# Transformer layer with windowed attention, top-k attention and gated feed-forward

A Trainium2 kernel in raw Bass, and a series of changes to it. Each change is traced through the code, then its result is given.

The kernel normalises 2048 tokens and 16 meta tokens, projects them, prepares keys, runs a windowed and a top-k attention branch, and ends with mixing and a gated feed-forward part. Each phase is a block in which every engine runs its own stream, mostly in `Fori` loops over 128-row tiles or 512-token groups. Projection and feed-forward products split each fp32 operand into a high and a low part and add three matmuls in PSUM. In the attention phase the PSUM tensors `big` and `turn` are rings of two, while `misc` is a single tensor used four times per tile. Semaphores counted per tile or group order the engines, and drains order dependent steps within one engine.

## The inputs

The reference program's inputs, by name, type and shape:

~~~text
x: float32 [1, 2048, 1024]
meta_tokens: float32 [16, 1024]
ln0_g: float32 [1024]
ln0_b: float32 [1024]
w_in: float32 [1, 1024, 4040]
b_gate: float32 [1, 2048]
kv_norm_g: float32 [1, 128]
w_uk: float32 [1, 8, 128, 64]
w_uv: float32 [1, 8, 128, 64]
k_idx_g: float32 [1, 64]
k_idx_b: float32 [1, 64]
sinks: float32 [1, 8]
w_o_a: float32 [1, 512, 1024]
w_o_b: float32 [1, 512, 1024]
w_out: float32 [1, 1024, 1024]
ln1_g: float32 [1, 1024]
ln1_b: float32 [1, 1024]
w_ff_gate: float32 [1, 1024, 2816]
w_ff_up: float32 [1, 1024, 2816]
w_ff_down: float32 [1, 2816, 1024]
ln2_g: float32 [1, 1024]
ln2_b: float32 [1, 1024]
~~~

## The kernel

This version passes the check below. Parts that the changes do not touch are left out, as marked.

~~~python
from contextlib import ExitStack
import concourse.bass as bass
from concourse import mybir
ALU = mybir.AluOpType
ACT = mybir.ActivationFunctionType
AX = mybir.AxisListType.X
F32 = mybir.dt.float32
F32R = mybir.dt.float32r
I32 = mybir.dt.int32
P = 128
D = 1024
KT = D // P
SEQ = 2048
META = 16
L = SEQ + META
CHUNK = 64
HEADS = 8
DH = 64
TOPK = 256
DFF = 2816
FT = DFF // P
GROUP = 512
NG = SEQ // GROUP
TPG = GROUP // P
ALPHA = 2.0 ** 0.25
PAD = CHUNK
LP = L + PAD
BIG = 1e37
MARK = -3e38
R_QA, R_KA, R_VA, R_QB, R_CB, R_QI, R_KI, R_WI, R_GATE = 0, 512, 640, 768, 1280, 1408, 1920, 1984, 2048
SPLIT_CHUNKS = 16
GATE_COL = 1992
WIN = 2 * CHUNK + CHUNK
WA = META + WIN
WH = WA // 2
def f32(ap):
    return ap.bitcast(F32)
class Scope(ExitStack):
    def __init__(self, nc, tag):
        super().__init__()
        self.nc, self.tag = nc, tag
    def sb(self, name, shape, dt=F32):
        return self.enter_context(self.nc.sbuf_tensor(f"{self.tag}_{name}", shape, dt))
    def ps(self, name, shape):
        return self.enter_context(self.nc.psum_tensor(f"{self.tag}_{name}", shape, F32))
    def sem(self, name):
        return self.enter_context(self.nc.semaphore(f"{self.tag}_{name}"))
    def sems(self, name, n=2):
        return [self.sem(f"{name}{i}") for i in range(n)]
def matmul3(pe, out, lhs_hi, lhs_lo, rhs_hi, rhs_lo, start, stop):
    pe.matmul(out, lhs_lo, rhs_hi, start=start, stop=False)
    pe.matmul(out, lhs_hi, rhs_hi, start=False, stop=False)
    return pe.matmul(out, lhs_hi, rhs_lo, start=False, stop=stop)
# ... lines 54 to 86 left out
                def _(sp):
                    sp.dma_start(gain[:, :], ln0_g.rearrange("(a d) -> a d", a=1).to_broadcast([P, D])).then_inc(gb_loaded, 16)
                    sp.dma_start(shift[:, :], ln0_b.rearrange("(a d) -> a d", a=1).to_broadcast([P, D])).then_inc(gb_loaded, 16)
                    def load(u, k, n, r):
                        sp.wait_ge(x_free[u], k)
                        src = meta_tokens if r is None else x[0, bass.ds(r, P), :]
                        sp.dma_start(xt[u][0:n, :], src).then_inc(x_loaded[u], 16)
                    tiles(sp, load)
                    sp.wait_ge(zero_ready, 1)
                    sp.dma_start(proj[R_KA:R_KA + P, 0:PAD], zeros[:, :]).then_inc(zero_stored, 16)
                    for half_cols in range(2):
                        sp.dma_start(v_nat[0:PAD, half_cols * 64:half_cols * 64 + 64], zeros[0:PAD, :]).then_inc(zero_stored, 16)
                    sp.wait_ge(zero_stored, 48)
                @block.gpsimd
                def _(pool):
                    make_identity(nc, pool, ident, id_ready)
                    pool.memset(half[:, :], -0.5)
                    pool.memset(zeros[:, :], 0.0).then_inc(zero_ready, 1)
                    pool.drain()
                    def inverse_root(u, k, n, r):
                        pool.wait_ge(var_ready[u], k + 1)
                        pool.tensor_tensor(rstd[u][0:n, :], var_eps[u][0:n, :], half[0:n, :], ALU.pow).then_inc(rstd_ready[u], 1)
                    tiles(pool, inverse_root)
# ... lines 110 to 146 left out
                def _(pe):
                    pe.wait_ge(id_ready, 1)
                    def turn(u, k, n, r):
                        pe.wait_ge(h_ready[u], k + 1)
                        pe.wait_ge(turned_free[u], k)
                        for c in range(KT):
                            last = pe.transpose(turned[u][:, c, 0:n], hb[u][0:n, c * P:c * P + P], ident[0:n, 0:n])
                        last.then_inc(turned_ready[u], 1)
                    tiles(pe, turn)
                @block.scalar
                def _(act):
                    def high_part(u, k, n, r):
                        act.wait_ge(h_ready[u], k + 1)
                        dst = h0[0:META, :] if r is None else h0[bass.ds(r + META, P), :]
                        act.dma_start(dst, hb[u][0:n, :]).then_inc(h_stored[u], 16)
                        act.wait_ge(turned_ready[u], k + 1)
                        col = 0 if r is None else r + META
                        act.activation(h_hi[:, :, bass.ds(col, n)], turned[u][:, :, 0:n], ACT.Copy).then_inc(hi_ready[u], 1)
                    tiles(act, high_part)
                    act.wait_ge(h_stored[0], 16 * 9)
                    act.wait_ge(h_stored[1], 16 * 8)
# ... lines 168 to 210 left out
                def loaded(eng, u, k, gates):
                    eng.wait_ge(w_loaded[u], 32 * (k + 1) - 16 * half_plain if gates else 16 * (k + 1))
                @block.gpsimd
                def _(pool):
                    with pool.Fori(0, half_all) as k:
                        for u in range(2):
                            pool.wait_ge(hi_ready[u], k + 1)
                            pool.tensor_tensor(w_lo[u][:, :, :], raw[u][:, :, :], f32(w_hi[u][:, :, :]), ALU.subtract).then_inc(lo_ready[u], 1)
# ... lines 219 to 256 left out
                def _(dve):
                    with dve.Fori(0, half_plain) as k:
                        for u in range(2):
                            dve.wait_ge(stored[u], 16 * k)
                            for g in (0, 2):
                                dve.wait_ge(acc_ready[g], 2 * k + u + 1)
                                dve.tensor_copy(row[u][:, META + g * GROUP:META + (g + 1) * GROUP], acc[g][:, :]).then_inc(acc_free[g], 1)
                            dve.wait_ge(w_free[u], k + 1)
                            dve.tensor_copy(row[u][:, 0:META], acc_meta[u][:, 0:META]).then_inc(acc_free[NG], 1)
                @block.tensor
                def _(pe):
                    with pe.Fori(0, half_all) as k:
                        for u in range(2):
                            pe.wait_ge(hi_ready[u], k + 1)
                            pe.wait_ge(lo_ready[u], k + 1)
                            for g in range(NG + 1):
                                pe.wait_ge(acc_free[g], 2 * k + u)
                                out = acc[g][:, :] if g < NG else acc_meta[u][:, 0:META]
                                c0, c1 = (META + g * GROUP, META + (g + 1) * GROUP) if g < NG else (0, META)
                                for c in range(KT):
                                    last = matmul3(pe, out, w_hi[u][:, c, :], w_lo[u][:, c, :], h_hi[:, c, c0:c1],
                                                   h_lo[:, c, c0:c1], c == 0, c == KT - 1)
                                last.then_inc(acc_ready[g] if g < NG else w_free[u], 1)
# ... lines 280 to 310 left out
            def _(sp):
                sp.dma_start(cg[:, :], kv_norm_g.to_broadcast([P, P])).then_inc(g_loaded, 16)
                sp.dma_start(kg[:, :], k_idx_g.to_broadcast([P, DH])).then_inc(g_loaded, 16)
                sp.dma_start(kb[:, :], k_idx_b.to_broadcast([P, DH])).then_inc(g_loaded, 16)
                def load(u, k, n, j):
                    sp.wait_ge(nat_ready[u], k)
                    for dst, row, rows in ((cin, R_CB, P), (kin, R_KI, DH), (vin, R_VA, P)):
                        sp.dma_start(dst[u][0:rows, 0:n], proj[row:row + rows, bass.ds(j + PAD, n)]).then_inc(loaded[u], 16)
                tiles(sp, load)
            @block.gpsimd
            def _(pool):
                pool.memset(half[:, :], -0.5)
                make_identity(nc, pool, ident, const_ready)
                pool.drain()
                def step(u, k, n, j):
                    pool.wait_ge(var_ready[u], k + 1)
                    pool.tensor_tensor(rstd[u][0:n, :], var_eps[u][0:n, :], half[0:n, :], ALU.pow).then_inc(rstd_ready[u], 1)
                    pool.wait_ge(norm_ready[u], k + 1)
                    pool.tensor_copy(c_nat[0:n, bass.ds(j, P)], cn[u][0:n, :]).then_inc(copied[u], 1)
                tiles(pool, step)
            @block.tensor
            def _(pe):
                pe.wait_ge(const_ready, 1)
                def step(u, k, n, j):
                    pe.wait_ge(loaded[u], 48 * (k + 1))
                    pe.wait_ge(norm_ready[u], k)
                    pe.transpose(nat[u][0:n, 0:P], cin[u][:, 0:n], ident[:, :])
                    pe.transpose(nat_k[u][0:n, 0:DH], kin[u][:, 0:n], ident[0:DH, 0:DH])
                    pe.transpose(nat[u][0:n, P:2 * P], vin[u][:, 0:n], ident[:, :]).then_inc(nat_ready[u], 1)
                    pe.wait_ge(norm_ready[u], k + 1)
                    pe.wait_ge(lo_ready[u], k)
                    pe.transpose(back[u][:, 0:n], cn[u][0:n, :], ident[0:n, 0:n])
                    pe.transpose(back[u][:, P:P + n], kn[u][0:n, :, :].rearrange("p a d -> p (a d)"), ident[0:n, 0:n]).then_inc(back_ready[u], 1)
                tiles(pe, step)
# ... lines 345 to 386 left out
def attention(nc, proj, v_nat, w_uk, w_uv, sinks, attn, keys):
    c_nat, c_hi, c_lo, ki_hi, ki_lo = keys
    with Scope(nc, "at") as s:
# ... lines 390 to 437 left out
        big_ready, big_free = s.sems("big_ready"), s.sems("big_free")
        turn_ready, turn_free = s.sems("turn_ready"), s.sems("turn_free")
        pt_ready, pt_free = s.sems("pt_ready"), s.sems("pt_free")
        rel_ready, rel_free = s.sems("rel_ready"), s.sems("rel_free")
        misc_ready, misc_free = s.sem("misc_ready"), s.sem("misc_free")
        relm_ready, ql_hi_ready, ql_lo_ready = s.sem("relm_ready"), s.sem("ql_hi_ready"), s.sem("ql_lo_ready")
        stats_a, exp_a, rden_ready = s.sem("stats_a"), s.sem("exp_a"), s.sem("rden_ready")
        u_ready, p_ready, u_free = s.sem("u_ready"), s.sem("p_ready"), s.sems("u_free")
        ctx_ready, ctx_free = s.sem("ctx_ready"), s.sem("ctx_free")
        logits_seen = s.sem("logits_seen")
        o_ready, attn_stored = s.sem("o_ready"), s.sem("attn_stored")
        class Group:
            def __init__(self, g):
                self.g = g
                self.real = GROUP * (g + 1)
                self.width = META + self.real
                self.blocks = [(b, min(1024, self.real - b)) for b in range(0, self.real, 1024)]
                self.key_tiles = [(a, min(P, self.width - a)) for a in range(0, self.width, P)]
                self.key_fours = [self.key_tiles[a:a + 4] for a in range(0, len(self.key_tiles), 4)]
                nb, nf = len(self.blocks), len(self.key_fours)
                self.per_tile = {"big": 1 + HEADS * nb, "rel": HEADS * nb // 2,
                                 "turn": (2 + 4 + 1 + HEADS * nf + 1) // 2, "pt": (4 + HEADS * nf) // 2}
                self.at_start = {r: sum(Group(e).per_tile[r] * TPG for e in range(g)) for r in self.per_tile}
            def use(self, ring, t, n):
                return n % 2, self.at_start[ring] + (t - TPG * self.g) * self.per_tile[ring] + n // 2
        groups = [Group(g) for g in range(NG)]
        MISC_IDX, MISC_OA, MISC_META, MISC_OB = 0, 1, 2, 3
        def of_parity(tile, n):
            return tile[:, :, :].rearrange("p (j e) q -> p j e q", e=2)[:, :, n, :]
        def for_tiles(eng, body):
            for grp in groups:
                with eng.Fori(TPG * grp.g, TPG * grp.g + TPG) as t:
                    body(grp, t)
        with nc.Block() as block:
            @block.sync
            def _(sp):
# ... lines 474 to 476 left out
                for half in range(2):
                    sp.dma_start(k_win[half * DH:half * DH + DH, :, 0:META],
                                 proj[R_KA:R_KA + P, PAD:PAD + META].rearrange("(k d) c -> d k c", d=DH)).then_inc(w_loaded, 16)
                sp.dma_start(v_win[0:META, 0, :], v_nat[PAD:PAD + META, :]).then_inc(w_loaded, 16)
                def load(grp, t):
# ... lines 482 to 485 left out
                    win = bass.ds(w0, WIN)
                    sp.dma_start(qi[0:DH, :, :], proj[R_QI:R_QI + 512, cols].rearrange("(h d) c -> d h c", d=DH)).then_inc(q_loaded, 16)
                    sp.dma_start(qi[DH:P, :, :], proj[R_QI:R_QI + 512, cols].rearrange("(h d) c -> d h c", d=DH)).then_inc(q_loaded, 16)
                    sp.dma_start(qa[:, :, :], proj[R_QA:R_QA + 512, cols].rearrange("(j p) c -> p j c", p=P)).then_inc(q_loaded, 16)
                    sp.dma_start(qb[:, :, :], proj[R_QB:R_QB + 512, cols].rearrange("(j p) c -> p j c", p=P)).then_inc(q_loaded, 16)
                    sp.dma_start(wi[:, :], proj[R_WI:R_WI + HEADS, cols]).then_inc(q_loaded, 16)
                    for half in range(2):
                        sp.dma_start(k_win[half * DH:half * DH + DH, :, META:WA],
                                     proj[R_KA:R_KA + P, win].rearrange("(k d) c -> d k c", d=DH)).then_inc(q_loaded, 16)
                    sp.dma_start(v_win[META:WH, 0, :], v_nat[bass.ds(w0, WH - META), :]).then_inc(q_loaded, 16)
                    sp.dma_start(v_win[:, 1, :], v_nat[bass.ds(w0 + (WH - META), WH), :]).then_inc(q_loaded, 16)
# ... lines 497 to 499 left out
            def _(pool):
# ... lines 501 to 515 left out
                pool.iota(ints[:, 0:WIN], pattern=[[-1, WIN]], base=CHUNK, channel_multiplier=1).then_inc(iota_ready, 1)
                pool.drain()
                pool.wait_ge(const_ready, 1)
                def body(grp, t):
                    w = grp.width
                    pool.wait_ge(q_loaded, 16 * q_dmas * (t + 1))
                    scale = pair_scale[:, :].rearrange("p (j a) -> p j a", a=1).to_broadcast([P, HEADS // 2, P])
                    pool.tensor_tensor(qa_s[:, :, :], qa[:, :, :], scale, ALU.mult).then_inc(q_scaled, 1)
                    pool.tensor_tensor(qb_s[:, :, :], qb[:, :, :], scale, ALU.mult).then_inc(q_scaled, 1)
                    pool.drain()
                    pool.wait_ge(qi_hi, t + 1)
                    pool.tensor_tensor(qi_2[DH:P, :, :], qi[DH:P, :, :], f32(qi_2[DH:P, :, :]), ALU.subtract).then_inc(qi_lo, 1)
                    pool.drain()
                    pool.wait_ge(dist_ready, t + 1)
                    pool.tensor_tensor(dist[:, 0:w], dist[:, 0:w], hidden[:, 0:w], ALU.add).then_inc(dist_full, 1)
                    pool.wait_ge(exp_a, t + 1)
                    pool.tensor_tensor(rden_a[:, :], den_a[:, :], sink_e[:, :], ALU.add)
                    pool.drain()
                    pool.tensor_tensor(rden_a[:, :], rden_a[:, :], minus_one[:, :], ALU.pow).then_inc(rden_ready, 1)
                    pool.wait_ge(p_ready, HEADS * (t + 1))
# ... lines 536 to 538 left out
            def _(pe):
# ... lines 540 to 546 left out
                def body(grp, t):
# ... lines 548 to 553 left out
                        pe.wait_ge(big_free[u], k)
                        for h in range(4 * n, 4 * n + 4):
                            r = slice(h % 2 * DH, h % 2 * DH + DH)
                            at = h % 2 * 512 + h // 2 % 2 * 256
                            last = pe.matmul(big[u][:, at:at + WA], qa_s[r, h // 2, :], k_win[r, n, :],
                                             start=True, stop=True)
                        last.then_inc(big_ready[u], 1)
                    pe.wait_ge(misc_free, 4 * t)
                    pe.wait_ge(qi_lo, t + 1)
                    for h in range(HEADS):
                        out = misc[:, h * META:h * META + META]
                        pe.matmul(out, qi_2[:, h, :], ki_hi[:, 0:META], start=True, stop=False)
                        pe.matmul(out, qi_2[:, h, :], ki_lo[:, 0:META], start=False, stop=True)
                    pe.drain()
                    pe.transpose(misc[:, 128:128 + HEADS], wi[:, :], ident[0:HEADS, 0:HEADS]).then_inc(misc_ready, 1)
                    pe.wait_ge(q_scaled, 2 * t + 2)
                    for n in range(2):
                        u, k = grp.use("turn", t, n)
                        pe.wait_ge(turn_free[u], k)
                        r = slice(n * DH, n * DH + DH)
                        for j in range(HEADS // 2):
                            last = pe.matmul(turn[u][:, j * P:j * P + P], wuk_t[r, j, :], qb_s[r, j, :],
                                             start=True, stop=True)
                        last.then_inc(turn_ready[u], 1)
                    for h in range(HEADS):
                        for b, (a0, wb) in enumerate(grp.blocks):
                            u, k = grp.use("big", t, 2 + h * nb + b)
                            pe.wait_ge(big_free[u], k)
                            for a in range(0, wb, 512):
                                cols = slice(META + a0 + a, META + a0 + a + 512)
                                pe.matmul(big[u][:, a:a + 512], qi_2[:, h, :], ki_hi[:, cols], start=True, stop=False)
# ... lines 585 to 663 left out
                    for h in range(HEADS):
                        last = pe.matmul(misc[:, h * DH:h * DH + DH], ctx_t[:, h, :], wuv[:, h, :], start=True, stop=True)
                    last.then_inc(misc_ready, 1)
                    turn_output(1, 7 + HEADS * nf)
                for_tiles(pe, body)
            @block.scalar
            def _(act):
                act.wait_ge(wukt_ready, 1)
                act.activation(wuk_t[:, :, :], ctx[:, :].rearrange("p (j r) -> p j r", j=4), ACT.Copy).then_inc(wukt_ready, 1)
                act.wait_ge(iota_ready, 3)
                act.activation(base_a[:, META:WA], ints[:, 0:WIN], ACT.Abs).then_inc(iota_used, 1)
                act.wait_ge(const_ready, 1)
                def body(grp, t):
                    w = grp.width
                    nb, nf = len(grp.blocks), len(grp.key_fours)
                    act.wait_ge(q_loaded, 16 * q_dmas * (t + 1))
                    act.activation(qi_2[:, :, :], qi[:, :, :], ACT.Copy).then_inc(qi_hi, 1)
                    act.wait_ge(t_ready, t + 1)
                    act.activation(dist[:, 0:w], query_key[:, 0:w], ACT.Abs, bias=t_col[:, :]).then_inc(dist_ready, 1)
                    act.wait_ge(misc_ready, 4 * t + 1)
                    act.activation(w_idx[:, :], misc[:, 128:128 + HEADS], ACT.Copy, scale=HEADS ** -0.5 * DH ** -0.5)
                    act.activation(rel_meta[:, :, :], misc[:, 0:128].rearrange("p (h m) -> p h m", h=HEADS), ACT.Relu)
                    act.drain()
                    act.sem_inc(relm_ready, 1)
                    act.sem_inc(misc_free, 1)
                    for n in range(2):
                        u, k = grp.use("turn", t, n)
                        act.wait_ge(turn_ready[u], k + 1)
                        act.activation(of_parity(ql_hi, n), turn[u][:, :].rearrange("p (j q) -> p j q", j=4), ACT.Copy).then_inc(ql_hi_ready, 1)
                    for h in range(HEADS):
                        for b, (a0, wb) in enumerate(grp.blocks):
                            u, k = grp.use("big", t, 2 + h * nb + b)
                            v, kv = grp.use("rel", t, h * nb + b)
                            act.wait_ge(big_ready[u], k + 1)
                            act.wait_ge(rel_free[v], kv)
                            act.activation(rel[v][:, 0:wb], big[u][:, 0:wb], ACT.Relu)
                            act.drain()
                            act.sem_inc(rel_ready[v], 1)
# ... lines 702 to 716 left out
                    def output(branch, use_misc, n):
                        act.wait_ge(rden_ready, 2 * t + 1 + branch)
                        act.wait_ge(misc_ready, 4 * t + use_misc + 1)
                        rden = rden_a if branch == 0 else rden_b
                        for h in range(HEADS):
# ... lines 722 to 727 left out
                        act.wait_ge(attn_stored, 32 * t)
                        act.activation(o_t[branch][:, :, :], turn[u][:, :].rearrange("p (j q) -> p j q", j=4), ACT.Copy).then_inc(turn_free[u], 1)
                        act.drain()
                        act.dma_start(attn[branch * 512:branch * 512 + 512, bass.ds(t * P, P)].rearrange("(j p) c -> p j c", p=P),
# ... lines 732 to 748 left out
            def _(dve):
# ... lines 750 to 765 left out
                def body(grp, t):
# ... lines 767 to 777 left out
                    for n in range(2):
                        u, k = grp.use("big", t, n)
                        dve.wait_ge(big_ready[u], k + 1)
                        dve.tensor_tensor(u_a[:, 4 * n:4 * n + 4, :].rearrange("p (j e) c -> p e j c", e=2),
                                          big[u][:, :].rearrange("p (e j c) -> p e j c", e=2, j=2)[:, :, :, 0:WA],
                                          dist_a[:, :].rearrange("p (a b c) -> p a b c", a=1, b=1).to_broadcast([P, 2, 2, WA]),
                                          ALU.subtract).then_inc(big_free[u], 1)
                    dve.drain()
                    dve.tensor_reduce(max_a[:, :], u_a[:, :, :], AX, ALU.max)
                    dve.drain()
                    dve.tensor_tensor(max_a[:, :], max_a[:, :], sink_u[:, :], ALU.max)
                    dve.drain()
                    dve.tensor_tensor(bias_a[:, :], max_a[:, :], neg_slope[:, :], ALU.mult)
                    dve.tensor_tensor(sink_e[:, :], sink_u[:, :], max_a[:, :], ALU.subtract)
                    dve.drain()
                    dve.tensor_tensor(sink_e[:, :], sink_e[:, :], slope[:, :], ALU.mult).then_inc(stats_a, 1)
                    for n in range(2):
                        u, k = grp.use("turn", t, n)
                        dve.wait_ge(ql_hi_ready, 2 * t + n + 1)
                        dve.tensor_tensor(of_parity(ql_lo, n), turn[u][:, :].rearrange("p (j q) -> p j q", j=4),
                                          f32(of_parity(ql_hi, n)), ALU.subtract)
                        dve.drain()
                        dve.sem_inc(turn_free[u], 1)
                        dve.sem_inc(ql_lo_ready, 1)
                    for h in range(HEADS):
                        def add(dst, src, prev, op, free=None):
                            ins = dve.scalar_tensor_tensor(out=dst, in0=src, scalar=w_idx[:, h:h + 1], in1=prev, op0=ALU.mult, op1=op)
                            if free is not None:
                                ins.then_inc(free, 1)
                        op = ALU.add if h else ALU.subtract
                        prev = score if h else hidden
                        dve.drain()
                        if h == 0:
                            dve.wait_ge(relm_ready, t + 1)
                        add(score[:, 0:META], rel_meta[:, h, :], prev[:, 0:META], op)
                        for b, (a0, wb) in enumerate(grp.blocks):
                            v, kv = grp.use("rel", t, h * nb + b)
                            dve.wait_ge(rel_ready[v], kv + 1)
                            cols = slice(META + a0, META + a0 + wb)
                            add(score[:, cols], rel[v][:, 0:wb], prev[:, cols], op, rel_free[v])
                    dve.drain()
                    with dve.Fori(0, TOPK // 8 // 2) as _:
                        for _ in range(2):
# ... lines 821 to 828 left out
                    dve.drain()
                    dve.wait_ge(misc_ready, 4 * t + MISC_META + 1)
                    dve.tensor_tensor(u_meta[:, :, :], misc[:, 0:128].rearrange("p (h m) -> p h m", h=HEADS),
                                      dist[:, 0:META].rearrange("p (a m) -> p a m", a=1).to_broadcast([P, HEADS, META]), ALU.subtract).then_inc(misc_free, 1)
                    dve.drain()
                    for h in range(HEADS):
                        dve.wait_ge(u_free[h % 2], HEADS // 2 * t + h // 2)
                        dve.tensor_scalar(u_b[h % 2][:, 0:META], u_meta[:, h, :], 1.0, None, ALU.mult, ALU.max, accum_out=max_b[:, h, 0:1])
                        for b, (a0, wb) in enumerate(grp.blocks):
                            u, k = grp.use("big", t, 2 + (HEADS + h) * nb + b)
                            dve.wait_ge(big_ready[u], k + 1)
                            dve.sem_inc(logits_seen, 1)
                            cols = slice(META + a0, META + a0 + wb)
                            dve.tensor_tensor_reduce(u_b[h % 2][:, cols], big[u][:, 0:wb], dist[:, cols], 1.0, MARK,
                                                     ALU.subtract, ALU.max, max_b[:, h, b + 1:b + 2]).then_inc(big_free[u], 1)
                        dve.drain()
                        dve.tensor_reduce(max_1[:, h:h + 1], max_b[:, h, 0:nb + 1], AX, ALU.max)
                        dve.drain()
                        dve.tensor_scalar(bias_b[:, h:h + 1], max_1[:, h:h + 1], -2.0 ** -(h + 1), None, ALU.mult).then_inc(u_ready, 1)
                for_tiles(dve, body)
def mix_and_ffn(nc, proj, attn, h0, w_o_a, w_o_b, w_out, ln1_g, ln1_b, w_gate, w_up, w_down, ln2_g, ln2_b, out):
    with Scope(nc, "ff") as s:
# ... lines 851 to 873 left out
        Y, M, F, Z = 0, 4, 8, 8 + FT
        PAIRS = Z + FT // 2
        with nc.Block() as block:
            @block.sync
            def _(sp):
# ... lines 879 to 883 left out
                with sp.Fori(0, NG) as g:
                    sp.wait_ge(out_stored, 16 * TPG * g)
                    sp.dma_start(resid[:, :, :].rearrange("p a (b c) -> p (a b) c", c=GROUP),
                                 attn.rearrange("(k p) c -> p k c", p=P)[:, :, bass.ds(g * GROUP, GROUP)]).then_inc(att_loaded, 16)
                    def chunk(u, k, parts):
                        sp.wait_ge(lo_ready[u], g * PAIRS + k)
                        for dst, src in parts:
                            sp.dma_start(dst, src).then_inc(w_loaded[u], 16)
                    with sp.Fori(0, 4) as i:
                        for u in range(2):
# ... lines 894 to 896 left out
                            for b in range(2):
                                sp.dma_start(gates[u][:, b, :], proj[bass.ds(c * P + R_GATE + b * D, P), bass.ds(g * GROUP + PAD + META, GROUP)]).then_inc(gates_loaded[u], 16)
                    sp.wait_ge(att_lo, g + 1)
                    sp.dma_start(resid[:, :, :], h0[bass.ds(g * GROUP + META, GROUP), :].rearrange("(a p) d -> p a d", p=P)).then_inc(h0_loaded, 16)
                    with sp.Fori(0, 4) as i:
                        for u in range(2):
                            chunk(u, M + i, [(raw[u][:, :], rows(w_out, 2 * i + u))])
                    with sp.Fori(0, FT) as i:
                        chunk(0, F + i, [(as_k(raw[0]), cols(w_gate, i))])
                        chunk(1, F + i, [(as_k(raw[1]), cols(w_up, i))])
                    with sp.Fori(0, FT // 2) as i:
                        for u in range(2):
                            chunk(u, Z + i, [(raw[u][:, :], rows(w_down, 2 * i + u))])
            @block.gpsimd
            def _(pool):
                pool.memset(half[:, :], -0.5)
                make_identity(nc, pool, ident, const_ready)
                pool.drain()
                with pool.Fori(0, NG) as g:
                    def low_part(u, k):
                        pool.wait_ge(hi_ready[u], g * PAIRS + k + 1)
                        pool.tensor_tensor(w_lo[u][:, :], raw[u][:, :], f32(w_hi[u][:, :]), ALU.subtract).then_inc(lo_ready[u], 1)
                    def inverse_roots(n):
                        with pool.Fori(0, TPG) as a:
                            pool.wait_ge(var_ready, 2 * TPG * g + n * TPG + a + 1)
                            pool.tensor_tensor(rstd[:, :], var_eps[:, :], half[:, :], ALU.pow).then_inc(rstd_ready, 1)
                    pool.wait_ge(att_hi, g + 1)
                    pool.tensor_tensor(f_lo[:, 0:8, :], resid[:, :, :].rearrange("p a (b c) -> p (a b) c", c=GROUP), f32(f_hi[:, 0:8, :]),
                                       ALU.subtract).then_inc(att_lo, 1)
                    with pool.Fori(0, F) as i:
                        for u in range(2):
                            low_part(u, i)
                    inverse_roots(0)
                    with pool.Fori(F, PAIRS) as i:
                        for u in range(2):
                            low_part(u, i)
                    inverse_roots(1)
            @block.scalar
            def _(act):
                with act.Fori(0, NG) as g:
                    def high_part(u, k, double=False):
                        act.wait_ge(w_loaded[u], 16 * (PAIRS + 4) * g + (32 * (k + 1) if double else 16 * (k + 1) + 64))
                        act.wait_ge(w_used[u], g * PAIRS + k)
                        act.activation(w_hi[u][:, :], raw[u][:, :], ACT.Copy).then_inc(hi_ready[u], 1)
                    act.wait_ge(att_loaded, 16 * (g + 1))
                    act.wait_ge(w_used[1], g * PAIRS)
                    act.activation(f_hi[:, 0:8, :], resid[:, :, :].rearrange("p a (b c) -> p (a b) c", c=GROUP), ACT.Copy).then_inc(att_hi, 1)
                    with act.Fori(0, 4) as i:
                        for u in range(2):
                            high_part(u, Y + i, True)
                            act.wait_ge(mix_ready, 8 * g + 2 * i + u + 1)
                            act.activation(f_hi[:, bass.ds(8 + 2 * i + u, 1), :], mixed[:, :].rearrange("p (a c) -> p a c", a=1), ACT.Copy).then_inc(mix_hi, 1)
                    with act.Fori(0, 4) as i:
                        for u in range(2):
                            high_part(u, M + i)
                    with act.Fori(0, TPG) as a:
                        for b in range(2):
                            act.wait_ge(h1_turned, 2 * TPG * g + 2 * a + b + 1)
                            act.activation(h1_hi[:, 4 * b:4 * b + 4, bass.ds(a * P, P)], bank[:, b, :].rearrange("p (k c) -> p k c", c=P),
                                           ACT.Copy).then_inc(h1_hi_ready, 1)
                    def gate(n, i):
# ... lines 958 to 960 left out
                        act.wait_ge(feat_ready, FT * g + i + 1)
                        act.activation(f_hi[:, bass.ds(i, 1), :], feature[:, :].rearrange("p (a c) -> p a c", a=1), ACT.Copy).then_inc(feat_hi, 1)
                    high_part(0, F)
                    high_part(1, F)
# ... lines 965 to 978 left out
                    with act.Fori(0, TPG) as a:
                        act.wait_ge(h2_ready, TPG * g + a + 1)
                        act.dma_start(out[0, bass.ds(g * GROUP + a * P, P), :], resid[:, bass.ds(a, 1), :].rearrange("p a d -> p (a d)")).then_inc(out_stored, 16)
                act.wait_ge(out_stored, 16 * TPG * NG)
            @block.vector
            def _(dve):
                dve.wait_ge(ln_loaded, 64)
                with dve.Fori(0, NG) as g:
                    def one(ap):
                        return ap.rearrange("p a c -> p (a c)")
                    with dve.Fori(0, 4) as i:
                        for u in range(2):
                            n = 2 * i + u
                            dve.wait_ge(gates_loaded[u], 32 * (4 * g + i + 1))
                            dve.wait_ge(w_used[u], g * PAIRS + Y + i + 1)
                            dve.tensor_tensor(part_a[:, :], bank[:, 2 * u, :], gates[u][:, 0, :], ALU.mult)
                            dve.tensor_tensor(part_b[:, :], bank[:, 2 * u + 1, :], gates[u][:, 1, :], ALU.mult)
                            dve.drain()
                            dve.sem_inc(gates_used[u], 1)
                            dve.sem_inc(acc_free, 1)
                            dve.tensor_tensor(mixed[:, :], part_a[:, :], part_b[:, :], ALU.add).then_inc(mix_ready, 1)
                            dve.wait_ge(mix_hi, 8 * g + n + 1)
                            dve.tensor_tensor(one(f_lo[:, bass.ds(8 + n, 1), :]), mixed[:, :], f32(one(f_hi[:, bass.ds(8 + n, 1), :])), ALU.subtract).then_inc(mix_lo, 1)
                            dve.drain()
                    def layer_norm(stage, n, done):
                        for a in range(TPG):
                            x = resid[:, a, :]
                            for b in range(2):
                                dve.scalar_tensor_tensor(out=resid[:, a, b * 512:b * 512 + 512], in0=resid[:, a, b * 512:b * 512 + 512],
                                                         scalar=ALPHA, in1=bank[:, 2 * a + b, :], op0=ALU.mult, op1=ALU.add)
                            dve.drain()
                            dve.sem_inc(acc_free, 1)
                            for b in range(2):
                                dve.bn_stats(stats[:, b, :], resid[:, a, b * 512:b * 512 + 512])
                            dve.drain()
                            dve.bn_aggr(mean_var[:, :], stats[:, :, :])
                            dve.drain()
                            dve.tensor_scalar(var_eps[:, :], mean_var[:, 1:2], 1e-5, None, ALU.add).then_inc(var_ready, 1)
                            dve.wait_ge(rstd_ready, 2 * TPG * g + TPG * stage + a + 1)
                            dve.tensor_scalar(x, x, mean_var[:, 0:1], rstd[:, :], ALU.subtract, ALU.mult)
                            dve.drain()
                            dve.tensor_tensor(x, x, ln[n][:, :], ALU.mult)
                            dve.drain()
                            dve.tensor_tensor(x, x, ln[n + 1][:, :], ALU.add).then_inc(done, 1)
# ... lines 1023 to 1025 left out
                    with dve.Fori(0, TPG) as a:
                        for b in range(2):
                            dve.wait_ge(h1_hi_ready, 2 * TPG * g + 2 * a + b + 1)
                            dve.tensor_tensor(h1_lo[:, 4 * b:4 * b + 4, bass.ds(a * P, P)], bank[:, b, :].rearrange("p (k c) -> p k c", c=P),
                                              f32(h1_hi[:, 4 * b:4 * b + 4, bass.ds(a * P, P)]), ALU.subtract).then_inc(h1_lo_ready, 1)
                    with dve.Fori(0, FT // 2) as i:
                        for n in range(2):
# ... lines 1033 to 1036 left out
                            dve.wait_ge(feat_hi, FT * g + t + 1)
                            dve.tensor_tensor(one(f_lo[:, bass.ds(t, 1), :]), feature[:, :], f32(one(f_hi[:, bass.ds(t, 1), :])), ALU.subtract).then_inc(feat_lo, 1)
                            dve.drain()
                    dve.wait_ge(w_used[1], g * PAIRS + PAIRS)
                    layer_norm(1, 2, h2_ready)
            @block.tensor
            def _(pe):
                pe.wait_ge(const_ready, 1)
                ACC = 8 + 2 * TPG
                with pe.Fori(0, NG) as g:
                    def weights(u, k):
                        pe.wait_ge(hi_ready[u], g * PAIRS + k + 1)
                        pe.wait_ge(lo_ready[u], g * PAIRS + k + 1)
                    def turned(dst, u, first, count, hi, lo, hi_first):
                        for c in range(count):
                            w = slice((first + c) * P, (first + c) * P + P)
                            last = matmul3(pe, dst, w_hi[u][:, w], w_lo[u][:, w], hi[:, hi_first + c, :], lo[:, hi_first + c, :],
                                           c == 0, c == count - 1)
                        return last
                    with pe.Fori(0, 4) as i:
                        for u in range(2):
                            pe.wait_ge(att_lo, g + 1)
                            pe.wait_ge(acc_free, ACC * g)
                            weights(u, Y + i)
                            pe.wait_ge(mix_ready, 8 * g + 2 * i)
                            turned(bank[:, 2 * u, :], u, 0, 4, f_hi, f_lo, 0)
                            turned(bank[:, 2 * u + 1, :], u, 4, 4, f_hi, f_lo, 4).then_inc(w_used[u], 1)
                    def natural(u, first, last_one, hi, lo, at):
                        for a in range(TPG):
                            for b in range(2):
                                q, c = slice(a * P, a * P + P), slice(b * 512, b * 512 + 512)
                                last = matmul3(pe, bank[:, 2 * a + b, :], hi[:, at, q], lo[:, at, q], w_hi[u][:, c], w_lo[u][:, c],
                                               first, last_one)
                        last.then_inc(w_used[u], 1)
                    pe.wait_ge(acc_free, ACC * g + 8)
                    for c in range(8):
                        weights(c % 2, M + c // 2)
                        pe.wait_ge(mix_lo, 8 * g + 8)
                        natural(c % 2, c == 0, c == 7, f_hi, f_lo, 8 + c)
                    pe.wait_ge(acc_free, ACC * g + 8 + TPG)
                    for a in range(TPG):
                        pe.wait_ge(h1_ready, TPG * g + a + 1)
                        for b in range(2):
                            if a:
                                pe.wait_ge(h1_lo_ready, 2 * TPG * g + 2 * (a - 1) + b + 1)
                            for c in range(4):
                                last = pe.transpose(bank[:, b, c * P:c * P + P], resid[:, a, (4 * b + c) * P:(4 * b + c) * P + P], ident[:, :])
                            last.then_inc(h1_turned, 1)
                    with pe.Fori(0, FT // 2) as i:
                        for n in range(2):
                            pe.wait_ge(h1_lo_ready, 2 * TPG * (g + 1))
                            pe.wait_ge(feat_ready, FT * g + 2 * i)
                            for u in range(2):
                                weights(u, F + 2 * i + n)
                                turned(bank[:, 4 * n + u, :], u, 0, 8, h1_hi, h1_lo, 0).then_inc(w_used[u], 1)
                    pe.wait_ge(feat_lo, FT * (g + 1))
                    for c in range(FT):
                        weights(c % 2, Z + c // 2)
                        natural(c % 2, c == 0, c == FT - 1, f_hi, f_lo, c)
def build(nc, x, meta_tokens, ln0_g, ln0_b, w_in, b_gate, kv_norm_g, w_uk, w_uv, k_idx_g, k_idx_b, sinks, w_o_a, w_o_b,
          w_out, ln1_g, ln1_b, w_ff_gate, w_ff_up, w_ff_down, ln2_g, ln2_b, out, phases=4):
    h0 = nc.dram_tensor("h0", (L, D), F32, kind="Internal").ap()
    proj = nc.dram_tensor("proj", (4096, LP), F32, kind="Internal").ap()
    v_nat = nc.dram_tensor("v_nat", (LP, P), F32, kind="Internal").ap()
    attn = nc.dram_tensor("attn", (D, SEQ), F32, kind="Internal").ap()
# ... lines 1102 to 1112 left out
_INS = ["x", "meta_tokens", "ln0_g", "ln0_b", "w_in", "b_gate", "kv_norm_g", "w_uk", "w_uv", "k_idx_g", "k_idx_b", "sinks",
        "w_o_a", "w_o_b", "w_out", "ln1_g", "ln1_b", "w_ff_gate", "w_ff_up", "w_ff_down", "ln2_g", "ln2_b"]
def kernel(**inputs):
# ... lines 1116 to 1120 left out
    for name in _INS:
        a = np.ascontiguousarray(inputs[name])
        arrays[f"in_{name}"] = a
        args.append(nc.dram_tensor(f"in_{name}", a.shape, mybir.dt.from_np(a.dtype), kind="ExternalInput").ap())
    args.append(nc.dram_tensor("out_0", (1, SEQ, D), F32, kind="ExternalOutput").ap())
# ... lines 1126 to 1129 left out
~~~

## The check

Each version is built for the chip and then run in the instruction-level simulator with its race detector on. The run must end, and the outputs must be finite and agree with the reference within bounds. A version can fail by a data race (a PSUM bank conflict among them), a semaphore race, a deadlock, NaN or inf, wrong values, a read of memory that it has not written, or a refusal by the build. The simulator fills memory that was never written with NaN and refuses most reads of bytes that still belong to an earlier tile.

## Change 1, to the kernel above

~~~diff
--- before.py
+++ after.py
@@ -807,8 +807,6 @@
                         op = ALU.add if h else ALU.subtract
                         prev = score if h else hidden
                         dve.drain()
-                        if h == 0:
-                            dve.wait_ge(relm_ready, t + 1)
                         add(score[:, 0:META], rel_meta[:, h, :], prev[:, 0:META], op)
                         for b, (a0, wb) in enumerate(grp.blocks):
                             v, kv = grp.use("rel", t, h * nb + b)
@@ -837,7 +835,6 @@
                         for b, (a0, wb) in enumerate(grp.blocks):
                             u, k = grp.use("big", t, 2 + (HEADS + h) * nb + b)
                             dve.wait_ge(big_ready[u], k + 1)
-                            dve.sem_inc(logits_seen, 1)
                             cols = slice(META + a0, META + a0 + wb)
                             dve.tensor_tensor_reduce(u_b[h % 2][:, cols], big[u][:, 0:wb], dist[:, cols], 1.0, MARK,
                                                      ALU.subtract, ALU.max, max_b[:, h, b + 1:b + 2]).then_inc(big_free[u], 1)
@@ -907,6 +904,9 @@
                     with sp.Fori(0, FT // 2) as i:
                         for u in range(2):
                             chunk(u, Z + i, [(raw[u][:, :], rows(w_down, 2 * i + u))])
+            def weights_ready(eng, g, u, k):
+                split = isinstance(k, tuple)
+                pass
             @block.gpsimd
             def _(pool):
                 pool.memset(half[:, :], -0.5)
@@ -999,7 +999,6 @@
                             dve.tensor_tensor(mixed[:, :], part_a[:, :], part_b[:, :], ALU.add).then_inc(mix_ready, 1)
                             dve.wait_ge(mix_hi, 8 * g + n + 1)
                             dve.tensor_tensor(one(f_lo[:, bass.ds(8 + n, 1), :]), mixed[:, :], f32(one(f_hi[:, bass.ds(8 + n, 1), :])), ALU.subtract).then_inc(mix_lo, 1)
-                            dve.drain()
                     def layer_norm(stage, n, done):
                         for a in range(TPG):
                             x = resid[:, a, :]
~~~

The change drops the `relm_ready` wait in `dve`, the `logits_seen` increment and the drain after the `f_lo` subtraction of the mix loop, and adds a helper that nothing shown calls. Two things are to be checked: whether `act` has finished `rel_meta` and `w_idx` before the first `add` reads them, and whether `mixed` is rewritten only after that subtraction has read it.

In `act`, the copy into `w_idx` and the Relu into `rel_meta` are followed by `act.drain()`, and only after it come the two `turn` copies that carry `.then_inc(ql_hi_ready, 1)`. In `dve`, the loop ahead of the first `add` runs `dve.wait_ge(ql_hi_ready, 2 * t + n + 1)` for `n` of 0 and 1. The copies give two increments per tile, so a count of `2 * t + 1` is reached only behind that drain in tile `t`. Both operands of `add` are complete without `relm_ready`. The printed code has no wait on `logits_seen`.

The `f_lo` subtraction reads `mixed`. The next trip writes `part_a` and `part_b`, runs the `dve.drain()` that remains, and only then writes `mixed`, so the drain stands between the read and the rewrite. The read by `act` is covered by `dve.wait_ge(mix_hi, 8 * g + n + 1)`. That wait also frees `part_a` and `part_b`: the sum that reads them raised `mix_ready`, which `act` awaited before raising `mix_hi`.

Verdict: it passes the check.

Result: the version passed the check.

## Change 2, on top of change 1

~~~diff
--- before.py
+++ after.py
@@ -444,7 +444,6 @@
         stats_a, exp_a, rden_ready = s.sem("stats_a"), s.sem("exp_a"), s.sem("rden_ready")
         u_ready, p_ready, u_free = s.sem("u_ready"), s.sem("p_ready"), s.sems("u_free")
         ctx_ready, ctx_free = s.sem("ctx_ready"), s.sem("ctx_free")
-        logits_seen = s.sem("logits_seen")
         o_ready, attn_stored = s.sem("o_ready"), s.sem("attn_stored")
         class Group:
             def __init__(self, g):
@@ -522,8 +521,8 @@
                     scale = pair_scale[:, :].rearrange("p (j a) -> p j a", a=1).to_broadcast([P, HEADS // 2, P])
                     pool.tensor_tensor(qa_s[:, :, :], qa[:, :, :], scale, ALU.mult).then_inc(q_scaled, 1)
                     pool.tensor_tensor(qb_s[:, :, :], qb[:, :, :], scale, ALU.mult).then_inc(q_scaled, 1)
+                    pool.wait_ge(qi_hi, t + 1)
                     pool.drain()
-                    pool.wait_ge(qi_hi, t + 1)
                     pool.tensor_tensor(qi_2[DH:P, :, :], qi[DH:P, :, :], f32(qi_2[DH:P, :, :]), ALU.subtract).then_inc(qi_lo, 1)
                     pool.drain()
                     pool.wait_ge(dist_ready, t + 1)
@@ -563,9 +562,8 @@
                     for h in range(HEADS):
                         out = misc[:, h * META:h * META + META]
                         pe.matmul(out, qi_2[:, h, :], ki_hi[:, 0:META], start=True, stop=False)
-                        pe.matmul(out, qi_2[:, h, :], ki_lo[:, 0:META], start=False, stop=True)
-                    pe.drain()
-                    pe.transpose(misc[:, 128:128 + HEADS], wi[:, :], ident[0:HEADS, 0:HEADS]).then_inc(misc_ready, 1)
+                        last = pe.matmul(out, qi_2[:, h, :], ki_lo[:, 0:META], start=False, stop=True)
+                    last.then_inc(misc_ready, 1)
                     pe.wait_ge(q_scaled, 2 * t + 2)
                     for n in range(2):
                         u, k = grp.use("turn", t, n)
@@ -799,6 +797,7 @@
                         dve.drain()
                         dve.sem_inc(turn_free[u], 1)
                         dve.sem_inc(ql_lo_ready, 1)
+                    dve.wait_ge(relm_ready, t + 1)
                     for h in range(HEADS):
                         def add(dst, src, prev, op, free=None):
                             ins = dve.scalar_tensor_tensor(out=dst, in0=src, scalar=w_idx[:, h:h + 1], in1=prev, op0=ALU.mult, op1=op)
@@ -999,6 +998,7 @@
                             dve.tensor_tensor(mixed[:, :], part_a[:, :], part_b[:, :], ALU.add).then_inc(mix_ready, 1)
                             dve.wait_ge(mix_hi, 8 * g + n + 1)
                             dve.tensor_tensor(one(f_lo[:, bass.ds(8 + n, 1), :]), mixed[:, :], f32(one(f_hi[:, bass.ds(8 + n, 1), :])), ALU.subtract).then_inc(mix_lo, 1)
+                            dve.drain()
                     def layer_norm(stage, n, done):
                         for a in range(TPG):
                             x = resid[:, a, :]
@@ -1006,6 +1006,8 @@
                                 dve.scalar_tensor_tensor(out=resid[:, a, b * 512:b * 512 + 512], in0=resid[:, a, b * 512:b * 512 + 512],
                                                          scalar=ALPHA, in1=bank[:, 2 * a + b, :], op0=ALU.mult, op1=ALU.add)
                             dve.drain()
+                            if stage == 0 and a == 0:
+                                pass
                             dve.sem_inc(acc_free, 1)
                             for b in range(2):
                                 dve.bn_stats(stats[:, b, :], resid[:, a, b * 512:b * 512 + 512])
@@ -1052,10 +1054,10 @@
                             last = matmul3(pe, dst, w_hi[u][:, w], w_lo[u][:, w], hi[:, hi_first + c, :], lo[:, hi_first + c, :],
                                            c == 0, c == count - 1)
                         return last
+                    pe.wait_ge(att_lo, g + 1)
+                    pe.wait_ge(acc_free, ACC * g)
                     with pe.Fori(0, 4) as i:
                         for u in range(2):
-                            pe.wait_ge(att_lo, g + 1)
-                            pe.wait_ge(acc_free, ACC * g)
                             weights(u, Y + i)
                             pe.wait_ge(mix_ready, 8 * g + 2 * i)
                             turned(bank[:, 2 * u, :], u, 0, 4, f_hi, f_lo, 0)
@@ -1081,9 +1083,9 @@
                             for c in range(4):
                                 last = pe.transpose(bank[:, b, c * P:c * P + P], resid[:, a, (4 * b + c) * P:(4 * b + c) * P + P], ident[:, :])
                             last.then_inc(h1_turned, 1)
+                    pe.wait_ge(h1_lo_ready, 2 * TPG * (g + 1))
                     with pe.Fori(0, FT // 2) as i:
                         for n in range(2):
-                            pe.wait_ge(h1_lo_ready, 2 * TPG * (g + 1))
                             pe.wait_ge(feat_ready, FT * g + 2 * i)
                             for u in range(2):
                                 weights(u, F + 2 * i + n)
~~~

The change takes the `wi` transpose and a drain out of `pe`, moves the `misc_ready` increment to the last meta matmul, hoists several waits, and restores the mix-loop drain. Two things are to be checked: whether `att_lo` and `acc_free`, waited on once per group, still cover every `turned` call of the loop, and whether `misc[:, 128:128 + HEADS]` holds transposed `wi` when `act` fills `w_idx`.

`pe.wait_ge(att_lo, g + 1)` and `pe.wait_ge(acc_free, ACC * g)` name neither `i` nor `u`. Their thresholds are equal in all eight passes of the 4-by-2 loop, and no printed line lowers either semaphore. One wait per group ahead of the loop covers all 16 `turned` calls. The waits that change per trip, `weights(u, Y + i)` and the one on `mix_ready`, stay inside.

The meta matmuls write `misc[:, h * META:h * META + META]`; with 8 heads and `META` of 16 they fill columns 0 to 127. The last one raises `misc_ready`, so in tile 0 `act` passes `act.wait_ge(misc_ready, 4 * t + 1)` and copies `misc[:, 128:128 + HEADS]` into `w_idx`.

The deleted transpose was the printed line that put `wi` there. The other printed writer of columns 128 to 135 is the matmul into `misc[:, h * DH:h * DH + DH]`, near the end of the `pe` body. In tile 0 `act` therefore reads PSUM that was never written.

Verdict: it reads memory that it has not written, or goes out of bounds.

Result: the version read memory that it had not written, or went out of bounds.

~~~text
RuntimeError: Attempt to read data for psum tensor at_misc (id: 19) accessed memory that's uninitialized
~~~

## Change 3, on top of change 1

~~~diff
--- before.py
+++ after.py
@@ -444,7 +444,6 @@
         stats_a, exp_a, rden_ready = s.sem("stats_a"), s.sem("exp_a"), s.sem("rden_ready")
         u_ready, p_ready, u_free = s.sem("u_ready"), s.sem("p_ready"), s.sems("u_free")
         ctx_ready, ctx_free = s.sem("ctx_ready"), s.sem("ctx_free")
-        logits_seen = s.sem("logits_seen")
         o_ready, attn_stored = s.sem("o_ready"), s.sem("attn_stored")
         class Group:
             def __init__(self, g):
@@ -522,8 +521,8 @@
                     scale = pair_scale[:, :].rearrange("p (j a) -> p j a", a=1).to_broadcast([P, HEADS // 2, P])
                     pool.tensor_tensor(qa_s[:, :, :], qa[:, :, :], scale, ALU.mult).then_inc(q_scaled, 1)
                     pool.tensor_tensor(qb_s[:, :, :], qb[:, :, :], scale, ALU.mult).then_inc(q_scaled, 1)
+                    pool.wait_ge(qi_hi, t + 1)
                     pool.drain()
-                    pool.wait_ge(qi_hi, t + 1)
                     pool.tensor_tensor(qi_2[DH:P, :, :], qi[DH:P, :, :], f32(qi_2[DH:P, :, :]), ALU.subtract).then_inc(qi_lo, 1)
                     pool.drain()
                     pool.wait_ge(dist_ready, t + 1)
@@ -560,19 +559,19 @@
                         last.then_inc(big_ready[u], 1)
                     pe.wait_ge(misc_free, 4 * t)
                     pe.wait_ge(qi_lo, t + 1)
+                    pe.transpose(misc[:, 128:128 + HEADS], wi[:, :], ident[0:HEADS, 0:HEADS])
                     for h in range(HEADS):
                         out = misc[:, h * META:h * META + META]
                         pe.matmul(out, qi_2[:, h, :], ki_hi[:, 0:META], start=True, stop=False)
-                        pe.matmul(out, qi_2[:, h, :], ki_lo[:, 0:META], start=False, stop=True)
-                    pe.drain()
-                    pe.transpose(misc[:, 128:128 + HEADS], wi[:, :], ident[0:HEADS, 0:HEADS]).then_inc(misc_ready, 1)
+                        last = pe.matmul(out, qi_2[:, h, :], ki_lo[:, 0:META], start=False, stop=True)
+                    last.then_inc(misc_ready, 1)
                     pe.wait_ge(q_scaled, 2 * t + 2)
                     for n in range(2):
                         u, k = grp.use("turn", t, n)
                         pe.wait_ge(turn_free[u], k)
-                        r = slice(n * DH, n * DH + DH)
-                        for j in range(HEADS // 2):
-                            last = pe.matmul(turn[u][:, j * P:j * P + P], wuk_t[r, j, :], qb_s[r, j, :],
+                        for h in range(4 * n, 4 * n + 4):
+                            r = slice(h % 2 * DH, h % 2 * DH + DH)
+                            last = pe.matmul(turn[u][:, (h - 4 * n) * P:(h - 4 * n) * P + P], wuk_t[r, h // 2, :], qb_s[r, h // 2, :],
                                              start=True, stop=True)
                         last.then_inc(turn_ready[u], 1)
                     for h in range(HEADS):
@@ -689,7 +688,7 @@
                     for n in range(2):
                         u, k = grp.use("turn", t, n)
                         act.wait_ge(turn_ready[u], k + 1)
-                        act.activation(of_parity(ql_hi, n), turn[u][:, :].rearrange("p (j q) -> p j q", j=4), ACT.Copy).then_inc(ql_hi_ready, 1)
+                        act.activation(ql_hi[:, 4 * n:4 * n + 4, :], turn[u][:, :].rearrange("p (h q) -> p h q", h=4), ACT.Copy).then_inc(ql_hi_ready, 1)
                     for h in range(HEADS):
                         for b, (a0, wb) in enumerate(grp.blocks):
                             u, k = grp.use("big", t, 2 + h * nb + b)
@@ -799,6 +798,7 @@
                         dve.drain()
                         dve.sem_inc(turn_free[u], 1)
                         dve.sem_inc(ql_lo_ready, 1)
+                    dve.wait_ge(relm_ready, t + 1)
                     for h in range(HEADS):
                         def add(dst, src, prev, op, free=None):
                             ins = dve.scalar_tensor_tensor(out=dst, in0=src, scalar=w_idx[:, h:h + 1], in1=prev, op0=ALU.mult, op1=op)
@@ -999,6 +999,7 @@
                             dve.tensor_tensor(mixed[:, :], part_a[:, :], part_b[:, :], ALU.add).then_inc(mix_ready, 1)
                             dve.wait_ge(mix_hi, 8 * g + n + 1)
                             dve.tensor_tensor(one(f_lo[:, bass.ds(8 + n, 1), :]), mixed[:, :], f32(one(f_hi[:, bass.ds(8 + n, 1), :])), ALU.subtract).then_inc(mix_lo, 1)
+                            dve.drain()
                     def layer_norm(stage, n, done):
                         for a in range(TPG):
                             x = resid[:, a, :]
@@ -1006,6 +1007,8 @@
                                 dve.scalar_tensor_tensor(out=resid[:, a, b * 512:b * 512 + 512], in0=resid[:, a, b * 512:b * 512 + 512],
                                                          scalar=ALPHA, in1=bank[:, 2 * a + b, :], op0=ALU.mult, op1=ALU.add)
                             dve.drain()
+                            if stage == 0 and a == 0:
+                                pass
                             dve.sem_inc(acc_free, 1)
                             for b in range(2):
                                 dve.bn_stats(stats[:, b, :], resid[:, a, b * 512:b * 512 + 512])
@@ -1052,10 +1055,10 @@
                             last = matmul3(pe, dst, w_hi[u][:, w], w_lo[u][:, w], hi[:, hi_first + c, :], lo[:, hi_first + c, :],
                                            c == 0, c == count - 1)
                         return last
+                    pe.wait_ge(att_lo, g + 1)
+                    pe.wait_ge(acc_free, ACC * g)
                     with pe.Fori(0, 4) as i:
                         for u in range(2):
-                            pe.wait_ge(att_lo, g + 1)
-                            pe.wait_ge(acc_free, ACC * g)
                             weights(u, Y + i)
                             pe.wait_ge(mix_ready, 8 * g + 2 * i)
                             turned(bank[:, 2 * u, :], u, 0, 4, f_hi, f_lo, 0)
@@ -1081,9 +1084,9 @@
                             for c in range(4):
                                 last = pe.transpose(bank[:, b, c * P:c * P + P], resid[:, a, (4 * b + c) * P:(4 * b + c) * P + P], ident[:, :])
                             last.then_inc(h1_turned, 1)
+                    pe.wait_ge(h1_lo_ready, 2 * TPG * (g + 1))
                     with pe.Fori(0, FT // 2) as i:
                         for n in range(2):
-                            pe.wait_ge(h1_lo_ready, 2 * TPG * (g + 1))
                             pe.wait_ge(feat_ready, FT * g + 2 * i)
                             for u in range(2):
                                 weights(u, F + 2 * i + n)
~~~

The change puts the `wi` transpose before the meta matmuls without a drain, fills `turn` and `ql_hi` by consecutive heads instead of by parity, and moves waits. Two things are to be checked: whether matmuls from alternating partition halves may write one `turn[u]` back to back, and whether `dve`'s `ql_lo` subtraction pairs each head of `turn[u]` with the same head of `ql_hi`.

`turn[u]` is read as four blocks of 128 fp32 columns, which is 512 columns or one 2 KiB bank. In the new loop, `h` of 0 takes operands from partitions 0 to 63 and writes columns 0 to 127; `h` of 1 takes partitions 64 to 127 and writes columns 128 to 255. Both outputs span all 128 partitions. The only wait inside the `n` loop, on `turn_free[u]`, stands before the first of them. The Trainium skill's page "PSUM — Partial Sum Buffer" says that different row tiles may not write one bank and quadrant at the same time, and leaves the ordering to software. These two are such row tiles with nothing between them, so they race; disjoint columns do not help.

`dve` still subtracts `f32(of_parity(ql_hi, n))`, heads 0, 2, 4, 6 for `n` of 0, while `turn[u]` now holds heads 0, 1, 2, 3. For that `n` only block 0 pairs. This second fault is met later, because `dve` waits on `ql_hi_ready`, which follows the `turn_ready` increment on the fourth matmul.

Verdict: it fails with a data race.

Result: the version failed with a data race.

~~~text
PsumBankConflict: PSUM bank conflict (core 0): PE WRITE(at_turn0) and the earlier PE WRITE(at_turn0) both use PSUM bank 4, partitions 0-31, and nothing orders them: the earlier instruction is PE instruction #4091 and engine PE is only synchronized with PE instructions through #4065. PSUM collision: two Tensor Engine matmuls from different row tiles (stationary operands at SBUF partitions 0 and 64, tiling mode 64x128) write the same PSUM bank quadrant (partitions 0-127 and 0-127) without ordering. The PE array runs different row tiles of one tiling mode concurrently; on trn2 this is NRT error 1004 (PSUM_COLLISION) at 4 or more fp32 columns per matmul and silently wrong sums at 1-2 columns. Order the two with a semaphore wait, or put them on different banks. (neuron-cc's scheduler fences such pairs, in a pass concourse does not run; Tile serializes the accesses to each PSUM bank.)
[cut]
~~~

## Change 4, on top of change 1

~~~diff
--- before.py
+++ after.py
@@ -444,7 +444,6 @@
         stats_a, exp_a, rden_ready = s.sem("stats_a"), s.sem("exp_a"), s.sem("rden_ready")
         u_ready, p_ready, u_free = s.sem("u_ready"), s.sem("p_ready"), s.sems("u_free")
         ctx_ready, ctx_free = s.sem("ctx_ready"), s.sem("ctx_free")
-        logits_seen = s.sem("logits_seen")
         o_ready, attn_stored = s.sem("o_ready"), s.sem("attn_stored")
         class Group:
             def __init__(self, g):
@@ -522,8 +521,8 @@
                     scale = pair_scale[:, :].rearrange("p (j a) -> p j a", a=1).to_broadcast([P, HEADS // 2, P])
                     pool.tensor_tensor(qa_s[:, :, :], qa[:, :, :], scale, ALU.mult).then_inc(q_scaled, 1)
                     pool.tensor_tensor(qb_s[:, :, :], qb[:, :, :], scale, ALU.mult).then_inc(q_scaled, 1)
+                    pool.wait_ge(qi_hi, t + 1)
                     pool.drain()
-                    pool.wait_ge(qi_hi, t + 1)
                     pool.tensor_tensor(qi_2[DH:P, :, :], qi[DH:P, :, :], f32(qi_2[DH:P, :, :]), ALU.subtract).then_inc(qi_lo, 1)
                     pool.drain()
                     pool.wait_ge(dist_ready, t + 1)
@@ -560,12 +559,12 @@
                         last.then_inc(big_ready[u], 1)
                     pe.wait_ge(misc_free, 4 * t)
                     pe.wait_ge(qi_lo, t + 1)
+                    pe.transpose(misc[:, 128:128 + HEADS], wi[:, :], ident[0:HEADS, 0:HEADS])
                     for h in range(HEADS):
                         out = misc[:, h * META:h * META + META]
                         pe.matmul(out, qi_2[:, h, :], ki_hi[:, 0:META], start=True, stop=False)
-                        pe.matmul(out, qi_2[:, h, :], ki_lo[:, 0:META], start=False, stop=True)
-                    pe.drain()
-                    pe.transpose(misc[:, 128:128 + HEADS], wi[:, :], ident[0:HEADS, 0:HEADS]).then_inc(misc_ready, 1)
+                        last = pe.matmul(out, qi_2[:, h, :], ki_lo[:, 0:META], start=False, stop=True)
+                    last.then_inc(misc_ready, 1)
                     pe.wait_ge(q_scaled, 2 * t + 2)
                     for n in range(2):
                         u, k = grp.use("turn", t, n)
@@ -794,11 +793,12 @@
                     for n in range(2):
                         u, k = grp.use("turn", t, n)
                         dve.wait_ge(ql_hi_ready, 2 * t + n + 1)
-                        dve.tensor_tensor(of_parity(ql_lo, n), turn[u][:, :].rearrange("p (j q) -> p j q", j=4),
-                                          f32(of_parity(ql_hi, n)), ALU.subtract)
+                        dve.tensor_tensor(ql_lo[:, 4 * n:4 * n + 4, :], turn[u][:, :].rearrange("p (h q) -> p h q", h=4),
+                                          f32(ql_hi[:, 4 * n:4 * n + 4, :]), ALU.subtract)
                         dve.drain()
                         dve.sem_inc(turn_free[u], 1)
                         dve.sem_inc(ql_lo_ready, 1)
+                    dve.wait_ge(relm_ready, t + 1)
                     for h in range(HEADS):
                         def add(dst, src, prev, op, free=None):
                             ins = dve.scalar_tensor_tensor(out=dst, in0=src, scalar=w_idx[:, h:h + 1], in1=prev, op0=ALU.mult, op1=op)
@@ -999,6 +999,7 @@
                             dve.tensor_tensor(mixed[:, :], part_a[:, :], part_b[:, :], ALU.add).then_inc(mix_ready, 1)
                             dve.wait_ge(mix_hi, 8 * g + n + 1)
                             dve.tensor_tensor(one(f_lo[:, bass.ds(8 + n, 1), :]), mixed[:, :], f32(one(f_hi[:, bass.ds(8 + n, 1), :])), ALU.subtract).then_inc(mix_lo, 1)
+                            dve.drain()
                     def layer_norm(stage, n, done):
                         for a in range(TPG):
                             x = resid[:, a, :]
@@ -1006,6 +1007,8 @@
                                 dve.scalar_tensor_tensor(out=resid[:, a, b * 512:b * 512 + 512], in0=resid[:, a, b * 512:b * 512 + 512],
                                                          scalar=ALPHA, in1=bank[:, 2 * a + b, :], op0=ALU.mult, op1=ALU.add)
                             dve.drain()
+                            if stage == 0 and a == 0:
+                                pass
                             dve.sem_inc(acc_free, 1)
                             for b in range(2):
                                 dve.bn_stats(stats[:, b, :], resid[:, a, b * 512:b * 512 + 512])
@@ -1052,10 +1055,10 @@
                             last = matmul3(pe, dst, w_hi[u][:, w], w_lo[u][:, w], hi[:, hi_first + c, :], lo[:, hi_first + c, :],
                                            c == 0, c == count - 1)
                         return last
+                    pe.wait_ge(att_lo, g + 1)
+                    pe.wait_ge(acc_free, ACC * g)
                     with pe.Fori(0, 4) as i:
                         for u in range(2):
-                            pe.wait_ge(att_lo, g + 1)
-                            pe.wait_ge(acc_free, ACC * g)
                             weights(u, Y + i)
                             pe.wait_ge(mix_ready, 8 * g + 2 * i)
                             turned(bank[:, 2 * u, :], u, 0, 4, f_hi, f_lo, 0)
@@ -1081,9 +1084,9 @@
                             for c in range(4):
                                 last = pe.transpose(bank[:, b, c * P:c * P + P], resid[:, a, (4 * b + c) * P:(4 * b + c) * P + P], ident[:, :])
                             last.then_inc(h1_turned, 1)
+                    pe.wait_ge(h1_lo_ready, 2 * TPG * (g + 1))
                     with pe.Fori(0, FT // 2) as i:
                         for n in range(2):
-                            pe.wait_ge(h1_lo_ready, 2 * TPG * (g + 1))
                             pe.wait_ge(feat_ready, FT * g + 2 * i)
                             for u in range(2):
                                 weights(u, F + 2 * i + n)
~~~

The change puts the `wi` transpose before the meta matmuls without a drain, indexes `dve`'s `ql_lo` subtraction by consecutive heads, and moves several waits. Two things are to be checked: whether slice `4 * n:4 * n + 4` of `ql_hi` and `ql_lo` names the heads that `turn[u]` holds, and whether `misc[:, 128:128 + HEADS]` keeps the transpose through the `start=True` matmuls.

`pe` fills block `j` of `turn[u]` from `qb_s[r, j, :]` with `r = slice(n * DH, n * DH + DH)`, and `qb` is loaded as `"(j p) c -> p j c"`, so block `j` is head `2j + n`. `act` stores through `of_parity(ql_hi, n)`: its first copy writes heads 0, 2, 4, 6 and its second heads 1, 3, 5, 7. For `n` of 0, `dve` now reads heads 0 to 3 of `ql_hi`.

Its wait asks `ql_hi_ready` for `2 * t + 1`, which the first copy alone supplies. Heads 1 and 3 come from the second copy, whose increment makes `2 * t + 2`; `dve` asks for that only at `n` of 1. No printed line orders the read after that write, so the two race. Block 1 is also head 2 paired with head 1, a fault of values that shows only in the outputs, after the race.

The transpose fills columns 128 to 135 of `misc`, the matmuls columns 0 to 127. By the Trainium skill's page "PSUM — Partial Sum Buffer", a first matmul clears bits and not data, so the transpose stays.

Verdict: it fails with a data race.

Result: the version failed with a data race.

~~~text
RaceCondition: Single-core race (core 0)
READ(at_ql_hi) without proper synchronization with prior op WRITE(at_ql_hi) which is Activation instruction #271, but this READ is only synchronized with Activation instructions through #270.
Prior Instruction I-4466 : ACT Activation wait:S[at_turn_ready1]>=R[Activation_tmp_4461] out=[dt.float32r@at_ql_hi_set+128:[[1024, 128], [256, 4], [1, 128]]] in=[dt.float32@at_turn1_set:[[512, 128], [1, 512]], 0, 1, 0] func=ActivationFunctionType.Copy  update:S[at_ql_hi_ready]++1
Current Instruction I-6529 : DVE TensorTensor wait:S[at_ql_hi_ready]>=R[DVE_tmp_6526] out=[dt.float32r@at_ql_lo_set:[[1024, 128], [1, 512]]] in=[dt.float32@at_turn0_set:[[512, 128], [1, 512]], dt.float32@at_ql_hi_set:[[1024, 128], [1, 512]]] op=AluOpType.subtract 
~~~

## Change 5, on top of change 1

~~~diff
--- before.py
+++ after.py
@@ -444,7 +444,6 @@
         stats_a, exp_a, rden_ready = s.sem("stats_a"), s.sem("exp_a"), s.sem("rden_ready")
         u_ready, p_ready, u_free = s.sem("u_ready"), s.sem("p_ready"), s.sems("u_free")
         ctx_ready, ctx_free = s.sem("ctx_ready"), s.sem("ctx_free")
-        logits_seen = s.sem("logits_seen")
         o_ready, attn_stored = s.sem("o_ready"), s.sem("attn_stored")
         class Group:
             def __init__(self, g):
@@ -522,8 +521,8 @@
                     scale = pair_scale[:, :].rearrange("p (j a) -> p j a", a=1).to_broadcast([P, HEADS // 2, P])
                     pool.tensor_tensor(qa_s[:, :, :], qa[:, :, :], scale, ALU.mult).then_inc(q_scaled, 1)
                     pool.tensor_tensor(qb_s[:, :, :], qb[:, :, :], scale, ALU.mult).then_inc(q_scaled, 1)
+                    pool.wait_ge(qi_hi, t + 1)
                     pool.drain()
-                    pool.wait_ge(qi_hi, t + 1)
                     pool.tensor_tensor(qi_2[DH:P, :, :], qi[DH:P, :, :], f32(qi_2[DH:P, :, :]), ALU.subtract).then_inc(qi_lo, 1)
                     pool.drain()
                     pool.wait_ge(dist_ready, t + 1)
@@ -560,12 +559,12 @@
                         last.then_inc(big_ready[u], 1)
                     pe.wait_ge(misc_free, 4 * t)
                     pe.wait_ge(qi_lo, t + 1)
+                    pe.transpose(misc[:, 128:128 + HEADS], wi[:, :], ident[0:HEADS, 0:HEADS])
                     for h in range(HEADS):
                         out = misc[:, h * META:h * META + META]
                         pe.matmul(out, qi_2[:, h, :], ki_hi[:, 0:META], start=True, stop=False)
-                        pe.matmul(out, qi_2[:, h, :], ki_lo[:, 0:META], start=False, stop=True)
-                    pe.drain()
-                    pe.transpose(misc[:, 128:128 + HEADS], wi[:, :], ident[0:HEADS, 0:HEADS]).then_inc(misc_ready, 1)
+                        last = pe.matmul(out, qi_2[:, h, :], ki_lo[:, 0:META], start=False, stop=True)
+                    last.then_inc(misc_ready, 1)
                     pe.wait_ge(q_scaled, 2 * t + 2)
                     for n in range(2):
                         u, k = grp.use("turn", t, n)
@@ -799,6 +798,7 @@
                         dve.drain()
                         dve.sem_inc(turn_free[u], 1)
                         dve.sem_inc(ql_lo_ready, 1)
+                    dve.wait_ge(relm_ready, t + 1)
                     for h in range(HEADS):
                         def add(dst, src, prev, op, free=None):
                             ins = dve.scalar_tensor_tensor(out=dst, in0=src, scalar=w_idx[:, h:h + 1], in1=prev, op0=ALU.mult, op1=op)
@@ -999,6 +999,7 @@
                             dve.tensor_tensor(mixed[:, :], part_a[:, :], part_b[:, :], ALU.add).then_inc(mix_ready, 1)
                             dve.wait_ge(mix_hi, 8 * g + n + 1)
                             dve.tensor_tensor(one(f_lo[:, bass.ds(8 + n, 1), :]), mixed[:, :], f32(one(f_hi[:, bass.ds(8 + n, 1), :])), ALU.subtract).then_inc(mix_lo, 1)
+                            dve.drain()
                     def layer_norm(stage, n, done):
                         for a in range(TPG):
                             x = resid[:, a, :]
@@ -1006,6 +1007,8 @@
                                 dve.scalar_tensor_tensor(out=resid[:, a, b * 512:b * 512 + 512], in0=resid[:, a, b * 512:b * 512 + 512],
                                                          scalar=ALPHA, in1=bank[:, 2 * a + b, :], op0=ALU.mult, op1=ALU.add)
                             dve.drain()
+                            if stage == 0 and a == 0:
+                                pass
                             dve.sem_inc(acc_free, 1)
                             for b in range(2):
                                 dve.bn_stats(stats[:, b, :], resid[:, a, b * 512:b * 512 + 512])
@@ -1052,10 +1055,10 @@
                             last = matmul3(pe, dst, w_hi[u][:, w], w_lo[u][:, w], hi[:, hi_first + c, :], lo[:, hi_first + c, :],
                                            c == 0, c == count - 1)
                         return last
+                    pe.wait_ge(att_lo, g + 1)
+                    pe.wait_ge(acc_free, ACC * g)
                     with pe.Fori(0, 4) as i:
                         for u in range(2):
-                            pe.wait_ge(att_lo, g + 1)
-                            pe.wait_ge(acc_free, ACC * g)
                             weights(u, Y + i)
                             pe.wait_ge(mix_ready, 8 * g + 2 * i)
                             turned(bank[:, 2 * u, :], u, 0, 4, f_hi, f_lo, 0)
@@ -1081,9 +1084,9 @@
                             for c in range(4):
                                 last = pe.transpose(bank[:, b, c * P:c * P + P], resid[:, a, (4 * b + c) * P:(4 * b + c) * P + P], ident[:, :])
                             last.then_inc(h1_turned, 1)
+                    pe.wait_ge(h1_lo_ready, 2 * TPG * (g + 1))
                     with pe.Fori(0, FT // 2) as i:
                         for n in range(2):
-                            pe.wait_ge(h1_lo_ready, 2 * TPG * (g + 1))
                             pe.wait_ge(feat_ready, FT * g + 2 * i)
                             for u in range(2):
                                 weights(u, F + 2 * i + n)
~~~

The change puts the `wi` transpose before the meta matmuls, drops the drain between them, signals `misc_ready` from the last matmul, and moves several waits. Two things are to be checked: whether `misc[:, 128:128 + HEADS]` keeps the transposed `wi` through the `start=True` matmuls into `misc`, and whether the transpose and those matmuls may write `misc` with no drain between them.

The transpose writes columns 128 to 135 of `misc`; the eight meta heads of 16 columns write 0 to 127. A `start=True` matmul clears the written bits of its whole bank, on the 32-partition quadrants it writes, but leaves data it does not write. No later matmul of this use accumulates onto columns 128 to 135, so the transposed `wi` stays. `wi` itself has arrived: `pe.wait_ge(qi_lo, t + 1)` rests on `pool`, which awaited `q_loaded` for the tile.

The transpose contracts the 8 partitions of `wi`, whereas `qi_2[:, h, :]` spans 128 partitions and every row group of the array. They are thus not two row tiles of one tiling mode, the pairing that collides in a bank. The Trainium skill's page "TensorE: Matmul & The Clock Gate" states that matmuls start and end in program order, so `last.then_inc(misc_ready, 1)` also signals the transpose, still once per tile.

The hoisted thresholds `g + 1`, `ACC * g` and `2 * TPG * (g + 1)` do not vary inside their loops. `pool` still waits for `qi_hi` before it subtracts.

Verdict: it passes the check.

Result: the version passed the check.
